# A change to a kernel

A Trainium2 kernel in raw Bass. Each change is traced through the code before it is run; then its result is given, and at the end why.

## The inputs

From the reference program:

~~~python
D_MODEL = 1024
BATCH = 1
SEQ = 512
DEPTH = 1
GRID_W = 64
PLE_DIM = 256
ATT_HEADS = 8
ATT_KV_HEADS = 2
HEAD_DIM = 128
Q_BLOCK = 128
ROPE_THETA = 10000.0
DN_HEADS = 8
DN_DK = 128
DN_DV = 128
CONV_K = 5
CHUNK = 64
EPS = 1e-6
ATT_W = ATT_HEADS * HEAD_DIM
KV_W = ATT_KV_HEADS * HEAD_DIM
DN_KW = DN_HEADS * DN_DK
DN_VW = DN_HEADS * DN_DV
IN_SIZES = (ATT_W, KV_W, KV_W, ATT_W,
            DN_KW, DN_KW, DN_VW, 2 * DN_HEADS, 2 * DN_HEADS, DN_VW,
            D_MODEL, D_MODEL)
IN_W = ATT_W + 2 * KV_W + ATT_W + 2 * DN_KW + DN_VW + 4 * DN_HEADS + DN_VW + 2 * D_MODEL
CTX_LEN = 256
GLA_HEADS = 4
GLA_DK = 64
GLA_DV = 128
GLA_WIDTH = GLA_HEADS * GLA_DV
GATE_RANK = 16
GATE_NORMALIZER = 16.0
POOL_WINDOWS = (2, 4, 8, 16)
POOL_GROUP = 128
POOL_WIDTH = POOL_GROUP * len(POOL_WINDOWS)
MIX_WIDTH = GLA_WIDTH + POOL_WIDTH
Q_COLS = GLA_HEADS * GLA_DK
K_COLS = GLA_HEADS * GLA_DK
V_COLS = GLA_WIDTH
G_COLS = GLA_WIDTH
A_COLS = 2 * GATE_RANK
OFF_K = Q_COLS
def setup_inputs(seed=0):
    out = dict(first_inputs(seed))
    for name, value in second_inputs(seed + 1).items():
        if name != "x":
            out[name + "_2"] = value
    return out
def setup_inputs(seed=0):
    import zlib
    import numpy as np
    out = dict(_drawn_inputs(seed))
    spreads = {}
    factors = {'q_norm': 7.639,
     'k_norm': 8.0,
     'ple_norm': 3.0,
     'norm1_g_2': 3.633,
     'b_decay_2': 3.991,
     'gla_norm_g_2': 23.201,
     'pool_scale_2': 15.747,
     'dn_norm': 5.037,
     'norm_post': 3.817,
     'norm2_g_2': 8.0}
    for name, (base, spread) in spreads.items():
        noise = np.random.default_rng([zlib.crc32(name.encode()), seed]).standard_normal(out[name].shape)
        drawn = base * np.exp(spread * noise) if base else spread * noise
        out[name] = __import__('jax').numpy.asarray(drawn.astype(out[name].dtype))
    for name, factor in factors.items():
        out[name] = (out[name] * factor).astype(out[name].dtype)
    return out
~~~

## The kernel

This version passes the check below. Parts that the changes do not touch are left out, as marked.

~~~python
import itertools
from contextlib import ExitStack
import numpy as np
import concourse.bass as bass
from concourse import mybir
F32 = mybir.dt.float32
U32 = mybir.dt.uint32
ALU = mybir.AluOpType
ACT = mybir.ActivationFunctionType
AXX = mybir.AxisListType.X
P = 128
SEQ, DM = 512, 1024
NT = SEQ // P
KC = DM // P
# ... lines 15 to 24 left out
H2, DK2, DV2 = 4, 64, 128
# ... lines 26 to 37 left out
WC = 256
CK = 64
NCK = SEQ // CK
C_ID, C_ONE, C_EPS = 0, 128, 256
C_SEL = C_EPS + 4
# ... lines 43 to 176 left out
        self.i, self.per, self.at = None, {}, None
# ... lines 178 to 182 left out
    def did(self, ins, sem=None, also=()):
        sem = self.chain if sem is None else sem
        ins.then_inc(sem, 1)
        self.raised[sem] = self.raised.get(sem, 0) + 1
        self.eng.wait_ge(sem, self.value(self.raised, sem))
        for s in also:
            self.raise_(s)
# ... lines 190 to 196 left out
    def need(self, sem, n=1):
        self.followed[sem] = self.followed.get(sem, 0) + n
        self.eng.wait_ge(sem, self.value(self.followed, sem))
# ... lines 200 to 208 left out
        self.at = (dict(self.raised), dict(self.followed))
# ... lines 210 to 212 left out
        for table, before in ((self.raised, self.at[0]), (self.followed, self.at[1])):
# ... lines 214 to 218 left out
def build(nc, a, out, dumps):
    ctx = ExitStack()
    with ctx:
        def sb(name, *shape):
            return ctx.enter_context(nc.sbuf_tensor(name, [P, *shape], F32))
        def sem(name):
            return ctx.enter_context(nc.semaphore(name))
        const = sb("const", C_N)
        ident = const[:, C_ID:C_ID + P]
# ... lines 228 to 238 left out
        fold = const[:, C_SEL:C_SEL + 32]
# ... lines 240 to 246 left out
        ss = small[:, 0:64]
# ... lines 248 to 263 left out
        top = [0]
        def at(off, *shape):
            n = int(np.prod(shape))
            assert off + n <= ARENA, (off, n)
            top[0] = off + n
            v = arena[:, off:off + n]
            if len(shape) == 1:
                return v
            names = "abcde"[:len(shape)]
            return v.rearrange(f"p ({' '.join(names)}) -> p {' '.join(names)}",
                               **{k: s for k, s in zip(names[1:], shape[1:])})
        K = 256
        hT = at(0, KC, SEQ)
        mixT = at(16 * K, KC, SEQ)
        B = 32 * K
# ... lines 279 to 293 left out
        top[0] = B + 76 * K
# ... lines 295 to 325 left out
        top[0] = D + 16 * K
# ... lines 327 to 371 left out
        junk = at(top[0], DM)
        xn = at(B + 16 * K, NT, DM)
# ... lines 374 to 376 left out
        g2T = at(B + 8 * K, H2, SEQ)
        catT = at(B + 16 * K, KC, SEQ)
# ... lines 379 to 385 left out
        la_at = top[0] = top[0] + DM
        la = at(top[0], NT + NTC, 512)
        G = top[0]
        pm = at(G, 2, NT, SEQ)
        top[0] = G + 2048
        kst_at = top[0]
        kst = at(top[0], NT + NTC, 512)
        sq4 = at(top[0], H2, SEQ)
        top[0] -= H2 * SEQ
# ... lines 395 to 402 left out
        scm01, scm23 = at(G, 4, SEQ), at(B + 66 * K, 4, SEQ)
        scm = [scm01[:, n] for n in range(4)] + [scm23[:, n] for n in range(4)]
# ... lines 405 to 413 left out
        zab = at(24 * K, 4, 512)
        rr = zab[:, 0]
        zabs = [at(28 * K, 4, 512)[:, n] for n in range(4)] + [gtrow[:, n * 512:(n + 1) * 512] for n in range(2)]
        x3 = x1
        x3n = at(B, NT, DM)
        h3T = h2T
        rowf = at(B + 16 * K, DM)
        rowg = at(B + 20 * K, DM)
        xg = at(B + 24 * K, 2, DM)
# ... lines 423 to 437 left out
        assert top[0] <= 24 * K
        lshift = at(ARENA - NG - NE, NG + NE)
        xe = at(24 * K, 2, KC, P)
        yb = at(0, 2, DM)
# ... lines 442 to 445 left out
        wout01 = at(top[0], 2, 2, DM)
        lexp = at(top[0], NT, NG + 1)
        pick = at(top[0], NT, 2, NE)
        picked = at(top[0], NT, NE)
        ewt = at(top[0], NT, 2)
        slot_f = at(top[0], NT, 2)
        tmax = at(top[0], 16)
        turns_u = at(top[0], 2).bitcast(U32)
        index = at(top[0], ROUNDS * NP + 4).bitcast(U32)
        y_index = at(top[0], ROUNDS * NP).bitcast(U32)
# ... lines 456 to 462 stand in the diff
        win = [win01[:, 0], win01[:, 1], wslot01[:, :, :].rearrange("p a (c n) -> p (a c) n", n=2 * DE),
               at(Y, KC, 2 * DE), at(B, KC, 2 * DE), at(B + 32 * K, KC, 2 * DE)]
        top[0] = Y + KC * 2 * DE
        wout = [wout01[:, 0], wout01[:, 1], at(top[0], 2, DM), at(top[0], 2, DM)]
        assert top[0] <= after_ygat
        top[0] = after_ygat
        row_f = at(top[0], ROUNDS * NP)
        row_k = at(top[0], ROUNDS * NP)
        tround = at(top[0], NT, 2)
        wout += [at(top[0], 2, DM), at(16 * K, 2, DM)]
        dummy = const[:, 0:DM]
        wout_early = {(0, 0): gtrow[:, :], (0, 1): const[:, C_HEAD:C_HEAD + DM]}
# ... lines 475 to 487 left out
        def end_banks(t):
            return (psv, psv, pss, pss)[t][:, 2 * (t % 2):2 * (t % 2) + 2, :]
        def scratch(name, *shape):
            return nc.dram_tensor(name, list(shape), F32, kind="Internal").ap()
        xn_dram = scratch("xn_dram", SEQ + 1, DM)
        mix_dram = scratch("mix_dram", P * KC * SEQ)
        y_dram = scratch("y_dram", 2 * SEQ + 1, DM)
        x3_dram = scratch("x3_dram", SEQ, DM)
        gs_dram = scratch("gs_dram", 2, DM)
        psv = ctx.enter_context(nc.psum_tensor("psv", [P, 4, 512], F32))
        pss = ctx.enter_context(nc.psum_tensor("pss", [P, 4, 512], F32))
        names = """chain_v chain_s chain_p phase full_v free_v full_s free_s ld_const ld_vecs ld_rope
# ... lines 500 to 505 left out
            sprev_ready sc_ready o2_ready sq2_ready rt2_ready cat_ready x3_raw x3_ready h3_ready lg_ready
            lexp_ready ld_out half_win win_used wout_used ld_gs yb_ready hidT_ready sil_ready hid_ready out_ready picked_ready icol_ready rows_saved first_ready
# ... lines 508 to 534 left out
        slot_of, before, turn_of, last = [], [], [], {}
# ... lines 536 to 546 left out
        at_key = {key: n for n, (key, _, _, _) in enumerate(weights)}
        def slot_view(n):
            _, _, kc, m = weights[n]
# ... lines 550 to 558 left out
        assert FREED == 4 * HALF
# ... lines 560 to 583 left out
                steps.append(("ada_rows", i))
            if i in (5, 19):
                steps.append(("ada_turn", i))
        S_ATT = 2 + 1 + 8 + 4 + 8
        V_TURN = 9 + NT + 1 + 2
        score_job = {}
        for what, i in steps:
# ... lines 591 to 597 stand in the diff
        SEVEN = [("qkv", 0), ("qkv", 2), ("qkv", 4),
                 ("ga", 0), ("ga", 2), ("bra", 0), ("bra", 2),
                 ("dz", 0), ("dz", 2), ("gd", 0), ("gd", 2), ("brd", 0), ("brd", 2),
                 ("wo", 0), ("wo", 2), ("pleg", 0), ("pleg", 2),
                 ("kv2", 0), ("vp2", 0), ("g2", 0), ("qp2", 0)]
        V_ATT = V_TURN + NH * NT
        SEVEN_JOB = [2, 5, 8, V_ATT, V_ATT + 3, V_ATT + 6, V_ATT + 9, V_ON, V_ON + 3, V_ON + 14, V_ON + 17, V_ON + 20, V_ON + 23,
# ... lines 605 to 631 left out
        def chunk(q, x):
            c = NCK - 1 - q if x else q
            return slice(c * CK, (c + 1) * CK)
        HX = [slice(0, CK), slice(CK, P)]
        def off_block(g, x):
            lower = x == g
            i, j = (32, 0) if lower else (0, 32)
            return slice(x * CK + i, x * CK + i + 32), slice(x * CK + j, x * CK + j + 32), j, i
# ... lines 640 to 645 left out
        def spread(v, n=P):
            return v.unsqueeze(2).broadcast_to([P, v.shape[1], n])
        def over(v, m):
            return v.unsqueeze(1).broadcast_to([P, m, v.shape[1]])
        def by4(v):
            return v.rearrange("p (h n) -> p h n", h=4)
        S_DECAY = 191
        S_NORM = 225
# ... lines 654 to 661 left out
        def state_at(d, m2, n):
            if n < 4:
                return swork[:, n % 2, d, m2, :]
# ... lines 665 to 667 left out
            return sprev[:, d, m2, 2 * t + u, :]
        def scale_rows(eng, L, V, g):
            for x in range(2):
                o = inv_N[HX[x], g, :, :]
                b = inv_b[HX[x], g, :]
                rows_ = b.unsqueeze(2).broadcast_to([CK, 32, 32]) if x == g else b.unsqueeze(1).broadcast_to([CK, 32, 32])
# ... lines 674 to 693 left out
        def _(pe):
            L = Lane(pe, None)
            jobs = {"v": 0, "s": 0}
# ... lines 697 to 699 left out
            def bank(r):
                n = jobs[r]
                if n >= 4:
                    pe.wait_ge(s["free_" + r], n - 3)
                jobs[r] += 1
                return banks[r][:, n % 4, :]
# ... lines 706 to 784 left out
            def turn_chunks(v):
# ... lines 786 to 789 left out
                m.then_inc(s["full_s"], 1)
# ... lines 791 to 794 left out
            def ada_rows():
# ... lines 796 to 801 left out
                m.then_inc(s["full_s"], 1)
                used("s", ("ada", ada[0]), ("ada", ada[0] + 1))
                ada[0] += 2
            def ada_turn():
# ... lines 806 to 810 left out
                m.then_inc(s["full_s"], 1)
# ... lines 812 to 819 left out
            m.then_inc(s["full_s"], 1)
# ... lines 821 to 824 left out
            m.then_inc(s["full_s"], 1)
# ... lines 826 to 839 left out
            strips(bank("s"), w, hT, SEQ).then_inc(s["full_s"], 1)
# ... lines 841 to 870 left out
            for what, i in steps:
                h, t = divmod(i, NT)
                if what == "scores":
                    mm(bank("s"), qkT[:, h, t * P:(t + 1) * P], qkT[:, NH + h // (NH // NKV), :], start=True,
                       stop=True).then_inc(s["full_s"], 1)
# ... lines 876 to 882 left out
                elif what == "head":
                    L.need(s["pT_ready"], NT)
                    kv = 1280 + (i // (NH // NKV)) * HD
                    product(bank("s"), [(atok[:, k, kv:kv + HD], pT[:, i % 2, k, :]) for k in range(NT)])\
                        .then_inc(s["full_s"], 1)
# ... lines 888 to 913 left out
            def off_first(n):
# ... lines 915 to 918 left out
                for h in range(NH):
                    for x in range(2):
                        ib, jb, jc, _ = off_block(g, x)
                        m = mm(o[jb, h * 32:(h + 1) * 32], dC[ib, h, jc:jc + 32], TTb[ib, g, q * 8 + h, :], start=True,
                               stop=True)
                m.then_inc(s["full_s"], 1)
            def off_second(n):
# ... lines 926 to 928 left out
                for h in range(NH):
                    for x in range(2):
                        _, jb, _, _ = off_block(g, x)
                        m = mm(o[jb, h * 32:(h + 1) * 32], T32[jb, g, q * 8 + h, :], dZ[jb, h, :], start=True, stop=True)
                m.then_inc(s["full_s"], 1)
# ... lines 934 to 941 left out
            def new_values(n, hg):
# ... lines 943 to 952 left out
                m.then_inc(s["full_s"], 1)
# ... lines 954 to 972 left out
            for j in range(24 + 2):
# ... lines 974 to 992 left out
                if 0 <= i < 16:
# ... lines 994 to 998 left out
                    m.then_inc(s["full_s"], 1)
# ... lines 1000 to 1006 left out
                if j in KK_AT:
                    pe.wait_ge(s["silu_ready"], NH)
                    for q in KK_AT[j]:
# ... lines 1010 to 1014 left out
                        m.then_inc(s["full_s"], 1)
# ... lines 1016 to 1109 left out
            for t in range(NT + NTC):
                mm(bank("s"), a2T[:, t * P:(t + 1) * P], wdec, start=True, stop=True).then_inc(s["full_s"], 1)
            seven(20, h2T, part_c, term_c, by_token=True)
            def decay_sums(n):
                d, m2 = divmod(n, 2)
                col = d * 256 + m2 * P
                for t0, many in ((0, NT), (NT, NTC)):
# ... lines 1117 to 1119 left out
                    m.then_inc(s["full_s"], 1)
            def decay_rests(t):
# ... lines 1122 to 1125 left out
                m.then_inc(s["full_s"], 1)
# ... lines 1127 to 1132 left out
            def pool_out(g):
                L.need(s["mT_ready"])
                mm(bank("s"), wpool[:, g, :], pmTs[:, g, :], start=True, stop=True).then_inc(s["full_s"], 1)
# ... lines 1136 to 1154 left out
            def gate_row(c0):
                o = bank("s")
                for c in range(4):
                    m = mm(o[:, c * P:(c + 1) * P], mod[:, 16 + c0 + c, 0:1].broadcast_to([P, P]), ident,
                           start=True, stop=True)
                m.then_inc(s["full_s"], 1)
            L.need(s["k2_ready"])
            for n in range(12):
# ... lines 1163 to 1168 left out
                if n == 9:
                    pe.wait_ge(s["ld_wrt"], 32)
                    o = bank("s")
                    product(o[:, 0:NG + NE], [(mod[:, 24 + c, 0:1].broadcast_to([P, P]), wrt[:, c, :])
                                              for c in range(KC)]).then_inc(s["full_s"], 1)
                for d in range(2):
                    t, u = chunk_at(d, n)
                    o = bank("v")
                    tok = slice(u * CH2, (u + 1) * CH2)
                    for m2 in range(2):
                        for hh in range(2):
                            h = 2 * m2 + hh
                            m = mm(o[HX[hh], m2 * P:(m2 + 1) * P], kst[tok, t, d * 256 + h * 64:d * 256 + (h + 1) * 64],
                                   v2[tok, t, h * P:(h + 1) * P], start=True, stop=True)
                    m.then_inc(s["full_v"], 1)
                if n % 2 == 0 and n < 2 * H2:
                    m2, d = divmod(n // 2, 2)
# ... lines 1186 to 1188 left out
                    for t in range(NT):
                        tk = slice(t * P, (t + 1) * P)
                        m = [mm(o[hh][:, tk], kb[HX[hh], d, m2, tk], qb[HX[hh], d, m2, tk], start=True, stop=True)
# ... lines 1192 to 1194 left out
            L.need(s["sc_ready"], 2 * H2)
            L.need(s["sprev_ready"])
            for m2 in range(2):
                o = [bank("s"), bank("s")]
                for d in range(2):
                    for hh in range(2):
                        h = 2 * m2 + hh
                        for t in range(NT):
                            tk = slice(t * P, (t + 1) * P)
                            mm(o[hh][:, tk], v2[:, t, h * P:(h + 1) * P], scm[2 * h + d][:, tk],
                               start=(d == 0 and t == 0), stop=False, skip_group_check=True)
                    for c in range(8):
                        ck = slice(c * CH2, (c + 1) * CH2)
                        m = [mm(o[hh][:, ck], sprev[HX[hh], d, m2, c, :], qb[HX[hh], d, m2, ck], start=False,
                                stop=(d == 1 and c == 7), skip_group_check=True) for hh in range(2)]
                for hh in range(2):
                    m[hh].then_inc(s["full_s"], 1)
            products_by["attention", 0] = jobs["s"]
            wo2 = [slot(("wo2", 0)), slot(("wo2", 1))] + wo23
# ... lines 1214 to 1216 left out
                L.need(s["h3_ready"])
                for c in range(KC):
                    if c == KC // 2:
                        L.need(s["half_ready"])
                    m = mm(o[:, 0:NG + NE], h3T[:, c, t * P:(t + 1) * P], wrt[:, c, :], start=(c == 0),
                           stop=(c == KC - 1))
                m.then_inc(s["full_v"], 1)
# ... lines 1224 to 1255 stand in the diff
                if t == NT - 1:
                    used("v", ("wo2", 0), ("wo2", 1))
                turn_x3(t - 1)
                for b in range(2, 4):
                    token_tile("v", wo2[b], t, catT)
                if t == NT - 1:
                    leave_stage(6)
# ... lines 1263 to 1281 left out
            for c0 in (0, 4):
                o = bank("s")
                for c in range(4):
                    m = mm(o[:, c * P:(c + 1) * P], mod[:, 40 + c0 + c, 0:1].broadcast_to([P, P]), ident,
                           start=True, stop=True)
                m.then_inc(s["full_s"], 1)
# ... lines 1288 to 1295 left out
            m.then_inc(s["full_s"], 1)
            def turn_xg(o, k, h):
                for c in range(4):
                    m = tr(o[:, c * P:(c + 1) * P], xg[:, k, h * 4 + c::KC], ident)
                m.then_inc(s["full_v"], 1)
            def first_half(o, k, w, freed, second_half_ready, before):
# ... lines 1302 to 1311 left out
                m.then_inc(s["full_s"], 1)
            def turn_hid(o, k, before):
                for c in range(2):
                    m = tr(o[:, c * P:(c + 1) * P], hid[:, k, c::2], ident)
                    if before and c == 0:
                        m.then_inc(s[before], 1)
                m.then_inc(s["full_s"], 1)
            def second_half(banks_, k, n, before):
                for c0, o in zip((0, 512), banks_):
                    for c in range(2):
                        for x in range(2):
                            m = mm(o[x * CAP:(x + 1) * CAP, :], hidT[:, k, c, x * CAP:(x + 1) * CAP],
                                   wout_home(n, x, c)[:, c0:c0 + 512], start=(c == 0), stop=(c == 1))
                            if before and c0 == c == x == 0:
                                m.then_inc(s[before], 1)
                    m.then_inc(s["full_v"], 1)
            assert jobs["s"] % 4 == S_MOE, jobs["s"]
            v0, s0 = jobs["v"], jobs["s"]
            rounds = rounds_of(pe)
            with pe.Fori(0, rounds) as r:
# ... lines 1332 to 1337 left out
                def sbank():
                    n = s0 + round_s[0]
                    round_s[0] += 1
                    pe.wait_ge(s["free_s"], r * (2 * NP) + (n - 3))
                    return pss[:, n % 4, :]
                def turn_pair(n):
                    k = n % 2
                    pe.wait_ge(s[f"xg_k{k}"], r * (HALF * 16) + 16 * (n // 2 + 1))
                    for h in range(2):
                        turn_xg(vbank(), k, h)
                def first(n, before, between=lambda: None):
# ... lines 1349 to 1413 left out
        def _(sp):
            issued = [0]
            def load(dst, src, name):
                sp.dma_start(dst, src).then_inc(s[name], 16)
            def stream_to(key):
                while True:
                    n = issued[0]
                    k, src, _, _ = weights[n]
# ... lines 1422 to 1428 left out
            def load_win(n, x, part=0, parts=1):
                k = n % RING
                c = slice(part * KC // parts, (part + 1) * KC // parts)
                sp.dma_start(win[2 * k + x][:, c, :], win_src[n, x][:, c, :]).then_inc(s["ld_win", k], 16)
            def load_win_halves(n):
                k = n % RING
                for h, signal in ((0, s["half_win"]), (1, s["ld_win", k])):
                    c = slice(h * KC // 2, (h + 1) * KC // 2)
                    for x in range(2):
                        sp.dma_start(win[2 * k + x][:, c, :], win_src[n, x][:, c, :]).then_inc(signal, 16)
            def load_wout(n, x):
                k = n % RING
                sp.dma_start(wout[2 * k + x], wout_src[n, x]).then_inc(s["ld_wout", k], 16)
            def load_wout_early(x, c):
                sp.dma_start(wout_early[x, c], wout_src[RING, x][:, c, :]).then_inc(s["ld_pm", 0], 16)
            def save(t):
                sp.wait_ge(s["x3_ready"], t + 1)
                sp.dma_start(xn_dram[t * P:(t + 1) * P, :], x3n[:, t, :]).then_inc(s["ld_tile", t], 16)
                sp.dma_start(x3_dram[t * P:(t + 1) * P, :], x3[:, t, :]).then_inc(s["ld_tile", t], 16)
            def third_pair(t):
                sp.wait_ge(s["ld_tile", t], 48)
                sp.wait_ge(s["half_ready"], 2 * NT + NTC + t + 1)
                for x in range(2):
                    load_win(2, x, t, NT)
# ... lines 1453 to 1456 left out
            load(const[:, C_HEAD:], a["c_masks"][:, C_HEAD:], "ld_const")
            load(rope, a["c_rope"], "ld_rope")
            load(qkn[:, 0, :], a["q_norm"].partition_broadcast(P), "ld_rope")
            load(qkn[:, 1, :], a["k_norm"].partition_broadcast(P), "ld_rope")
            load(gpar[:, 0, :], a["a_log"].rearrange("a d h -> a (d h)").partition_broadcast(P), "ld_res")
            load(gpar[:, 1, :], a["dt_bias"].rearrange("a d h -> a (d h)").partition_broadcast(P), "ld_res")
            stream_to(("qkv", 3))
            sp.wait_ge(s["zeroed"], 2)
            load(y_dram[0:2 * SEQ, :].rearrange("(p r) (h n) -> p (r h) n", p=P, h=2),
                 arow.rearrange("p a n -> p (a n)").unsqueeze(1).broadcast_to([P, 16, 2 * WC]), "rows_saved")
# ... lines 1467 to 1469 left out
            for t in range(NTC):
                load(ctxt[:, t, :], a["ctx_2"][0, t * P:(t + 1) * P, :], "ld_ctx")
            load(mixT.rearrange("p c n -> p (c n)"), mix_dram.rearrange("(p n) -> p n", p=P), "mix_kept")
            load(rowv, a["norm_post"].partition_broadcast(P), "ld_res")
            load(rowv2, a["ple_norm"].partition_broadcast(P), "ld_res")
            stream_to(("gd", 3))
            load(pinT, a["p_t"], "ld_p")
            stream_to(("brd", 3))
            for t in range(NT):
                load(x1[:, t, :], a["x"][0, t * P:(t + 1) * P, :], "ld_res")
            load(wa2, a["w_a2"].rearrange("p (c n) -> p c n", n=32), "ld_p")
            stream_to(("vp2", 1))
            await_stage(sp, 4)
            load(bdec, a["b_decay_2"].rearrange("a d k -> a (d k)").partition_broadcast(P), "ld_small")
# ... lines 1484 to 1487 left out
            load(wpool, a["w_pool_2"][0].rearrange("g c d -> c g d"), "ld_small")
# ... lines 1489 to 1491 left out
            for q in range(4):
                for d in range(2):
                    load(wdec[32 * q + RANK * d:32 * q + RANK * (d + 1), d * 256:(d + 1) * 256],
                         a["w_decay_2"][0, d], "ld_small")
            stream_to(("qp2", 1))
            stream_to(("wo2", 1))
# ... lines 1498 to 1502 left out
            load(gsp[:, :, :], gs_dram.rearrange("a (p c) -> p a c", p=P), "ld_gs")
            load(wrt[:, :, 0:4], a["w_router_group_2"][0].rearrange("(c p) n -> p c n", p=P), "ld_wrt")
            load(wrt[:, :, 4:36], a["w_router_expert_2"][0].rearrange("(c p) n -> p c n", p=P), "ld_wrt")
            sp.wait_ge(s["kst_ready"], NT + NTC)
            load(wo23[0], wo23_src[0], "ld_small")
            sp.wait_ge(s["sprev_ready"], 1)
            load(wo23[1], wo23_src[1], "ld_small")
            sp.wait_ge(s["full_s"], products_by["attention", 0])
# ... lines 1511 to 1516 stand in the diff
            r, many = products_by["block", len(weights) - 1]
# ... lines 1518 to 1533 stand in the diff
            for x, c in wout_early:
                load_wout_early(x, c)
            load(rowf, a["final_norm_g_2"].rearrange("(a n) -> a n", a=1).partition_broadcast(P), "ld_rowf")
            sp.wait_ge(s["lexp_ready"], 4)
            sp.wait_ge(s["turns_ready"], 2)
            load_wout(2, 1)
            rounds = rounds_of(sp)
            with sp.Fori(0, rounds) as r:
                def next_win(n):
                    for part in range(pieces[n]):
# ... lines 1544 to 1546 left out
                        else:
                            for x in range(2):
                                load_win(n, x, part, pieces[n])
                def next_wout(n, used):
                    sp.wait_ge(s["wout_used"], r * NP + used)
                    for x in range(2):
                        if n != RING or (x, 0) not in wout_early:
                            load_wout(n, x)
# ... lines 1555 to 1563 left out
                with sp.If(r + 1 < rounds):
                    for x, c in wout_early:
                        load_wout_early(x, c)
                    for k in range(RING):
                        used = max(n for n in range(NP) if n % RING == k) + 1
                        sp.wait_ge(s["win_used"], r * FREED + freed_by[used - 1])
                        for part in range(pieces[k]):
                            for x in range(2):
                                load_win(k, x, part, pieces[k])
# ... lines 1573 to 1576 left out
            def x3_again(t):
                sp.dma_start(x3[:, t, :], x3_dram[t * P:(t + 1) * P, :]).then_inc(s["ld_tile", t], 16)
# ... lines 1579 to 1582 left out
            for t in READ:
                if t in READ[2:]:
                    x3_again(t)
                for k in range(2):
                    sp.dma_start(ygat[:, k, t, :], y_dram[k * SEQ + t * P:k * SEQ + (t + 1) * P, :])\
                        .then_inc(s["ld_tile", t], 16)
            for n, t in enumerate(END):
                sp.wait_ge(s["out_ready"], n + 1)
                sp.dma_start(out[0, t * P:(t + 1) * P, :], x3[:, t, :]).then_inc(s["ld_out"], 16)
# ... lines 1592 to 1595 left out
        def _(act):
            L = Lane(act, s["chain_s"])
            seen = [0]
            A = nc.scalar.activation
            def full():
                L.need(s["full_s"])
                seen[0] += 1
                return pss[:, (seen[0] - 1) % 4, :]
            def evict(dst, n, sig, func=ACT.Copy, **kw):
                b = full()
# ... lines 1606 to 1608 left out
                L.did(A(dst, src, func, **kw), s[sig] if sig else None, [s["free_s"]])
# ... lines 1610 to 1613 left out
            def ada_rows():
                b = full()
                if not ada[0]:
                    act.wait_ge(s["rows_saved"], 16)
# ... lines 1618 to 1754 left out
            def off_first(n):
                g, _ = step_of(n)
                b = full()
                for x in range(2):
                    _, jb, _, _ = off_block(g, x)
                    L.did(A(dZ[jb, :, :], b[jb, 0:256].rearrange("p (h n) -> p h n", h=NH), ACT.Copy),
                          s["z_ready"] if x else None, [s["free_s"]] if x else [])
            def off_second(n):
                g, _ = step_of(n)
                act.wait_ge(s["tte_ready"], n + 1)
                b = full()
                for x in range(2):
                    _, jb, _, ic = off_block(g, x)
# ... lines 1768 to 1869 left out
            for t in range(NT):
                for c0 in (0, 512):
                    evict(et[:, t, c0:c0 + 512], 512, None)
            for t in range(NT):
                b = full()
                L.did(A(x1T[:, 4:8, t * P:(t + 1) * P], by4(b), ACT.Copy), None, [s["half_ready"], s["free_s"]])
# ... lines 1876 to 1886 left out
            def gated_squares(t):
                L.did(A(mo[:, t, :], et[:, t, :], ACT.Square, accum_out=ss[:, t:t + 1]), s["sums_ready"])
# ... lines 1889 to 1897 left out
            for t in range(NT):
                act.wait_ge(s["x1_ready"], NT + t + 1)
                L.did(A(sg[:, NT - 1, :], x1[:, t, :], ACT.Square, accum_out=ss[:, 32 + t:33 + t]))
                if t < 2:
                    context_value(t)
            L.did(A(ss[:, 32:32 + NT], ss[:, 32:32 + NT], ACT.Sqrt, bias=eps, scale=1.0 / DM), s["rs_out"])
# ... lines 1904 to 1909 left out
            corner_of(17, None, ACT.Copy, corner_c)
# ... lines 1911 to 1915 left out
            corner_of(18, None, ACT.Copy, corner_c)
# ... lines 1917 to 1924 left out
            L.need(s["full_s"], NT + NTC)
            seen[0] += NT + NTC
# ... lines 1927 to 1929 left out
            corner_of(20, None, ACT.Copy, corner_c)
            L.did(A(ss[:, 60:61], eps, ACT.Exp))
            act.sem_inc(s["phase"])
            for n in range(4):
                d, m2 = divmod(n, 2)
                if n == 2:
                    act.wait_ge(s["la_ready"], 4)
                    for j in range(2):
                        evict(q2T[:, j, :], SEQ, "k2_ready", ACT.Copy, scale=DK2 ** -0.5)
                b = full()
# ... lines 1940 to 1944 left out
                L.did(A(dec2[:, d, m2, 0:8], ends, ACT.Exp, scale=1.0 / GATE_NORM), s["bexp_ready"], [s["free_s"]])
                b = full()
                ends = b[:, 0:CTX].rearrange("p (c i) -> p c i", i=CH2)[:, :, CH2 - 1 if d == 0 else 0]
                L.did(A(dec2[:, d, m2, 8:12], ends, ACT.Exp, scale=1.0 / GATE_NORM), s["bexp_ready"], [s["free_s"]])
            for t in STATES:
                evict(kst[:, t, :], 512, "kexp_ready", ACT.Exp, scale=1.0 / GATE_NORM)
            L.did(A(ss[:, 60:61], eps, ACT.Sqrt))
            for g in range(4):
                b = full()
                L.did(A(catT[:, 4 + g, :], b, ACT.Copy, scale=cols[:, V_PS + g:V_PS + g + 1]), s["cat_ready"], [s["free_s"]])
            for c0 in (0, 512):
# ... lines 1956 to 1968 stand in the diff
                    turned(h3T, t - 1, gain[:, 16:24], None)
                if t == NT - 1:
                    turned(h3T, t, gain[:, 16:24], None)
                root(ss[:, t:t + 1])
            L.need(s["lg_ready"])
            L.did(A(lexp, lexp, ACT.Exp), s["lexp_ready"])
            for c0 in (0, 512):
                evict(rowg[:, c0:c0 + 512], 512, "lexp_ready")
            b = full()
            L.did(A(row_f[:, NP:], b[:, NP:ROUNDS * NP], ACT.Copy), s["lexp_ready"], [s["free_s"]])
            q0 = seen[0]
            def silu_of(k, job):
                L.need(s["full_s"])
                L.need(s["sil_used"])
                L.did(A(sil[:, k, :], pss[:, (q0 + job) % 4, 0:DE], ACT.Silu), None, [s["sil_ready"]])
            def hid_turned(k, job):
                L.need(s["full_s"])
                L.did(A(hidT[:, k, :, :], pss[:, (q0 + job) % 4, 0:2 * P].rearrange("p (c n) -> p c n", c=2),
                        ACT.Copy), None, [s["hidT_ready"], s["free_s"]])
            raised = {s["sil_ready"]: NP, s["hidT_ready"]: NP, s["free_s"]: NP, s["chain_s"]: 2 * NP, s["mask_kept"]: 1}
            followed = {s["full_s"]: 2 * NP, s["sil_used"]: NP, s["mask_turned"]: 1}
            rounds = rounds_of(act)
            with act.Fori(0, rounds) as r:
# ... lines 1992 to 2000 left out
                L.did(A(mask_t.rearrange("p t n -> p (t n)"), pss[:, q0 % 4, :], ACT.Copy), s["mask_kept"])
# ... lines 2002 to 2006 left out
            def root_of(n):
# ... lines 2008 to 2011 left out
                else:
                    act.wait_ge(s["x3_ready"], NT + n + 1 - sum(u in FOLDED for u in END[:n]))
                    x = x3[:, t, :]
                L.did(A(ygat[:, 0, t, :], x, ACT.Square, accum_out=ss[:, t:t + 1]), s["sq_ready"])
                L.did(A(ss[:, t:t + 1], ss[:, t:t + 1], ACT.Sqrt, bias=eps, scale=1.0 / DM), s["rs_out"])
            root_of(0)
            for t in FOLDED:
                act.wait_ge(s["ld_tile", t], 96)
                for k in range(2):
                    ins = A(ygat[:, k, t, :], ygat[:, k, t, :], ACT.Copy, scale=ewt[:, t, k:k + 1])
# ... lines 2022 to 2025 left out
        def _(pool):
# ... lines 2027 to 2037 left out
            def diagonal(n):
# ... lines 2039 to 2042 left out
                src = TT32[:, g, q * 8:(q + 1) * 8, :].unsqueeze(2).broadcast_to([P, NH, 2, 32])
                m = diag32.rearrange("p (a n) -> p a n", a=2).unsqueeze(1).broadcast_to([P, NH, 2, 32])
# ... lines 2045 to 2104 left out
            pool.wait_ge(s["full_s"], score_job[6 * NT - 1] + 1)
# ... lines 2106 to 2190 left out
            def gather(k, rows_):
                nc.gpsimd.indirect_dma_start(
                    xg[:, k, :], None, xn_dram, bass.IndirectOffsetOnAxis(rows_, 0),
                    bounds_check=SEQ, oob_is_err=False).then_inc(s[f"xg_k{k}"], 16)
# ... lines 2195 to 2207 left out
            pool.wait_ge(s["rows_saved"], 16 * 2)
# ... lines 2209 to 2247 left out
            for k in range(2):
                pool.wait_ge(s[f"xg_k{k}"], last * 16 + 32)
                pool.wait_ge(s[f"st_y{k}"], last * 16 + (32 - 16 * k))
        @block.vector
        def _(dve):
            L = Lane(dve, s["chain_v"])
            seen = [0]
            V = nc.vector
            def full():
                L.need(s["full_v"])
                seen[0] += 1
                return psv[:, (seen[0] - 1) % 4, :]
# ... lines 2260 to 2262 left out
            def squares(v, dst, j):
                L.did(V.tensor_tensor_reduce(j, v, v, 1.0, 0.0, ALU.mult, ALU.add, dst))
# ... lines 2265 to 2268 left out
            def mul(o, x, y, *sig):
                L.did(V.tensor_tensor(o, x, y, ALU.mult), *sig)
# ... lines 2271 to 2377 left out
            for i in range(NH * NT + 1):
                if i < NH * NT:
                    dve.wait_ge(s["full_s"], score_job[i] + 1)
# ... lines 2381 to 2704 left out
            L.did(V.reciprocal(ss[:, 32:32 + NT], ss[:, 32:32 + NT]))
# ... lines 2706 to 2717 left out
            for c0, n in ((0, SEQ), (SEQ, CTX)):
                b = full()
                L.did(V.tensor_copy(a2T[:, c0:c0 + n], b[:, 0:n]), s["a2_ready"], [s["free_v"]])
# ... lines 2721 to 2725 left out
            for t in range(NT + NTC):
                dve.wait_ge(s["full_s"], S_DECAY + t + 1)
                add(la[:, t, :], pss[:, (S_DECAY + t) % 4, :], bdec, None, [s["free_s"]])
# ... lines 2729 to 2738 left out
            def decayed(n):
                d, m2 = divmod(n, 2)
                L.need(s["bexp_ready"], 2)
                mul(qb[:, d, m2, :], q2T[:, m2, :], eb[:, n % 2, :])
                mul(kb[:, d, m2, :], k2T[:, m2, :], enb[:, n % 2, :], s["qb_ready"])
            def pooled(g):
                L.did(V.tensor_copy(pmTs[:, g, :], full()), s["mT_ready"], [s["free_v"]])
            def state_keys(t):
                L.need(s["kexp_ready"])
                kv = kst[:, t, :].rearrange("p (d n) -> p d n", d=2)
                mul(kv, kv, k2[:, t, :].unsqueeze(1).broadcast_to([P, 2, 256]), s["kst_ready"])
# ... lines 2750 to 2763 left out
            for n in range(12):
                for d in range(2):
                    b = full()
# ... lines 2767 to 2770 left out
                    ins = [V.scalar_tensor_tensor(state_at(d, m2, n + 1), state_at(d, m2, n), dec2[:, d, m2, c:c + 1],
                                                  b[:, m2 * P:(m2 + 1) * P], ALU.mult, ALU.add) for m2 in range(2)]
# ... lines 2773 to 2777 left out
                if n % 2 == 0 and n < 2 * H2:
                    m2, d = divmod(n // 2, 2)
                    for hh in range(2):
                        b = full()
                        mul(by4(scm[2 * (2 * m2 + hh) + d]), by4(b), over(blk[d], 4), s["sc_ready"], [s["free_v"]])
            L.raise_(s["sprev_ready"])
            for h in range(H2):
                L.need(s["rt2_ready"])
# ... lines 2786 to 2795 stand in the diff
                turned(h3T, t, gain[:, 16:24], None, "h3_ready")
            def logits(t):
                b = full()
# ... lines 2799 to 2805 stand in the diff
                    if t and b2 == 2:
                        turned_x3(t - 1)
                    cs = slice(b2 * WC, (b2 + 1) * WC)
                    b = full()
                    mul(tmp, b[:, 0:WC], gtrow[:, cs], s["free_v"])
                    add(x1[:, t, cs], x1[:, t, cs], tmp, s["x3_raw"] if b2 == 3 else None)
                if t == NT - 1:
# ... lines 2813 to 2815 left out
                if t < NT - 1:
                    norm(t)
                    scale(x3n[:, t, :], x3[:, t, :], ss[:, t:t + 1], s["x3_ready"])
            turned_x3(NT - 1)
            norm(NT - 1)
            scale(x3n[:, NT - 1, :], x3[:, NT - 1, :], ss[:, NT - 1:NT], s["x3_ready"])
            iota = const[:, C_IOTA:C_IOTA + NE]
            rev = const[:, C_REV:C_REV + EPG]
            L.did(V.tensor_copy(ycol, spare.broadcast_to([P, 2])), s["index_ready"])
            scale(rthr, iota[:, 1:ROUNDS], float(CAP))
            logits(NT - 1)
            def along(v, m):
                return v.unsqueeze(2).broadcast_to([P, v.shape[1], m])
            def first_largest(hot, at_, v, most, tmp):
# ... lines 2830 to 2832 left out
                mul(tmp, tmp, over(rev[:, 0:n], NT))
                L.did(V.tensor_reduce(at_, tmp, AXX, ALU.max))
                L.did(V.tensor_tensor(hot, tmp, along(at_, n), ALU.is_ge))
            gmax, gat, e1, e2, at1, at2, den, _ = [rcol[:, k, :] for k in range(8)]
            ghot = rgrp[:, 1]
            first_largest(ghot, gat, lg[:, :, 0:NG], gmax, rgrp[:, 0])
            ghot_e = ghot.unsqueeze(3).broadcast_to([P, NT, NG, EPG])
            by_group = rexp.rearrange("p t (g e) -> p t g e", g=NG)
            mul(by_group, lg[:, :, 4:36].rearrange("p t (g e) -> p t g e", g=NG), ghot_e)
# ... lines 2842 to 2846 left out
            L.did(V.tensor_tensor(lexp[:, :, NG], e2, e1, ALU.subtract), s["lg_ready"])
            for k in range(2):
                o = pick[:, :, k, :].rearrange("p t (g e) -> p t g e", g=NG)
                mul(o, ghot_e, rhot[:, k].unsqueeze(2).broadcast_to([P, NT, NG, EPG]))
# ... lines 2851 to 2855 left out
            mul(rtok, pick, const[:, C_TOK:C_TOK + 2 * NT].rearrange("p (t k) -> p t k", k=2).unsqueeze(3)
                .broadcast_to([P, NT, 2, NE]))
# ... lines 2858 to 2861 left out
            L.did(V.reciprocal(ewt[:, :, 0], den))
            mul(ewt[:, :, 1], ewt[:, :, 0], e)
            b = full()
            place = b[:, 0:NT * NE].rearrange("p (t n) -> p t n", t=NT).unsqueeze(2).broadcast_to([P, NT, 2, NE])
            mul(rplace, pick, place)
# ... lines 2867 to 2876 left out
            first_round = slice(0, NP)
            b = full()
# ... lines 2879 to 2987 left out
~~~

## The check

Each version is built for the chip and then run in the instruction-level simulator with its race detector on. The run must end, and the outputs must be finite and agree with the reference within bounds. A version can fail by a data race, a semaphore race, a deadlock, NaN or inf, wrong values, a read of memory that it has not written, or a refusal by the build. The simulator fills memory that was never written with NaN and refuses most reads of bytes that still belong to an earlier tile.

## Change 1, to the kernel above

~~~diff
--- before.py
+++ after.py
@@ -456,7 +456,7 @@
         icol = at(top[0], 2).bitcast(U32)
         ycol = at(top[0], 2).bitcast(U32)
         zero = arow[:, 0, 0:P]
-        ygat = at(top[0], 2, NT, DM)
+        ygat = at(131 * K, 2, NT, DM)
         Y = top[0] - 2 * NT * DM
         after_ygat = top[0]
         tok_at = at(0, NT, 2, ROUNDS, NE)
@@ -591,7 +591,7 @@
             if what == "scores":
                 score_job[i] = S_ATT + len(score_job) + sum(w in ("head", "ada_rows", "ada_turn", "gate")
                                                             for w, _ in steps[:steps.index((what, i))])
-        S_MOE = 0
+        S_MOE = 1
         KK_AT = {8: (0, 1), 9: (2, 3)}
         V_CONV = V_TURN + NH * NT + 12
         V_ON = V_CONV + 24 + 3 + (NCK - 1) * 10 + 2
@@ -1224,32 +1224,43 @@
             def turn_x3(t):
                 L.need(s["x3_raw"])
                 turn_features(x3[:, t, :])
+            first = [bank("v") for _ in range(4)]
+            def pooled_part(b):
+                for c in range(4, KC):
+                    mm(first[b][:, 0:WC], catT[:, c, 0:P], wo2[b][:, c, :], start=(c == 4), stop=False)
+            def spread_first():
+                L.need(s["o2_ready"])
+                assert jobs["s"] == S_NORM, jobs["s"]
+                o = bank("s")
+                for h in range(H2):
+                    m = mm(o[:, h * P:(h + 1) * P], ident[:, 32 * h:32 * h + 1].broadcast_to([P, P]), rr[:, 0:P],
+                           start=True, stop=True)
+                m.then_inc(s["full_s"], 1)
+            def spread_others():
+                L.need(s["o2_ready"])
+                for h in range(H2):
+                    hq = slice(h * 32, (h + 1) * 32)
+                    mm(bank("s")[:, 0:SEQ - P], fold[hq, 0:1].broadcast_to([32, P]), rr[hq, P:SEQ], start=True, stop=True)\
+                        .then_inc(s["full_s"], 1)
+            L.need(s["cat_ready"], 4)
+            for b in range(2):
+                pooled_part(b)
             L.need(s["sq2_ready"], H2)
             o = bank("s")
             for h in range(H2):
                 m = mm(o[h * 32:(h + 1) * 32, :], ones[:, 0:32], sq4[:, h, :], start=True, stop=True)
             m.then_inc(s["full_s"], 1)
-            first = [bank("v") for _ in range(4)]
+            pooled_part(2)
+            spread_first()
+            pooled_part(3)
+            L.need(s["cat_ready"])
             for b in range(4):
-                for c in range(4, KC):
-                    mm(first[b][:, 0:WC], catT[:, c, 0:P], wo2[b][:, c, :], start=(c == 4), stop=False)
-                if b == 1:
-                    L.need(s["o2_ready"])
-                    assert jobs["s"] == S_NORM, jobs["s"]
-                    for h in range(H2):
-                        hq = slice(h * 32, (h + 1) * 32)
-                        mm(bank("s"), fold[hq, 0:1].broadcast_to([32, P]), rr[hq, :], start=True, stop=True)\
-                            .then_inc(s["full_s"], 1)
-            L.need(s["cat_ready"], 4)
-            for c in range(2):
-                L.need(s["cat_ready"])
-                for b in range(4):
-                    mm(first[b][:, 0:WC], catT[:, c, 0:P], wo2[b][:, c, :], start=False, stop=False)
-            L.need(s["cat_ready"], 2)
-            for b in range(4):
-                for c in range(2, 4):
+                for c in range(4):
                     m = mm(first[b][:, 0:WC], catT[:, c, 0:P], wo2[b][:, c, :], start=False, stop=(c == 3))
                 m.then_inc(s["full_v"], 1)
+                if b == 1:
+                    spread_others()
+            L.need(s["cat_ready"], H2)
             for t in range(1, NT):
                 for b in range(2):
                     token_tile("v", wo2[b], t, catT)
@@ -1511,6 +1522,9 @@
             for x in range(2):
                 load_win(0, x)
             load_wout(2, 0)
+            sp.wait_ge(s["full_s"], S_NORM)
+            for x in range(2):
+                load_wout(1, x)
             for t in range(NT - 1):
                 save(t)
                 third_pair(t)
@@ -1518,16 +1532,11 @@
             sp.wait_ge(s["full_" + r], many)
             load_win(1, 0)
             await_stage(sp, 6)
+            load_win(1, 1)
             for x in range(2):
                 load_wout(0, x)
+            load(xn_dram[SEQ:, :].rearrange("o (p n) -> (o p) n", p=KC), zero[0:KC, :], "rows_saved")
             save(NT - 1)
-            load(xn_dram[SEQ:, :].rearrange("o (p n) -> (o p) n", p=KC), zero[0:KC, :], "rows_saved")
-            load_win(1, 1)
-            for x in range(2):
-                load_wout(1, x)
-            sp.wait_ge(s["lg_ready"], 1)
-            for k in range(2):
-                sp.wait_ge(s[f"xg_k{k}"], 16)
             third_pair(NT - 1)
             for k in range(2):
                 sp.wait_ge(s[f"st_y{k}"], 16)
@@ -1956,13 +1965,15 @@
                 evict(gtrow[:, c0:c0 + 512], 512, None)
             evict(lshift, NG + NE, None)
             L.need(s["qb_ready"], 4)
-            for h in range(H2):
-                b = full()
-                L.did(A(sq4[:, h, :], b, ACT.Square), s["sq2_ready"])
-                L.did(A(catT[:, h, :], b, ACT.Copy), s["rt2_ready"], [s["free_s"]])
+            for m2 in range(2):
+                both = [(2 * m2 + n, full()) for n in range(2)]
+                for h, b in both:
+                    L.did(A(sq4[:, h, :], b, ACT.Square), s["sq2_ready"])
+                for h, b in both:
+                    L.did(A(catT[:, h, :], b, ACT.Copy), s["rt2_ready"], [s["free_s"]])
             evict(rr, SEQ, "rt2_ready", ACT.Sqrt, bias=eps, scale=1.0 / DV2)
-            L.need(s["full_s"], H2)
-            seen[0] += H2
+            L.need(s["full_s"], H2 + 1)
+            seen[0] += H2 + 1
             act.sem_inc(s["phase"])
             for t in range(NT):
                 if t:
@@ -2786,10 +2797,17 @@
                 o = catT[:, h, :]
                 L.did(V.scalar_tensor_tensor(o, o, cols[:, V_GLA:V_GLA + 1], g2T[:, h, :], ALU.mult, ALU.mult))
             L.need(s["rt2_ready"])
-            L.did(V.reciprocal(rr, rr), s["o2_ready"])
+            def roots_of(c0, c1):
+                L.did(V.reciprocal(rr[:, c0:c1], rr[:, c0:c1]), s["o2_ready"])
+            roots_of(0, P)
+            dve.wait_ge(s["full_s"], S_NORM + 1)
+            o = catT[:, 0:H2, 0:P]
+            mul(o, o, by4(pss[:, S_NORM % 4, :]), s["cat_ready"], [s["free_s"]])
+            roots_of(P, SEQ)
             for h in range(H2):
-                dve.wait_ge(s["full_s"], S_NORM + H2)
-                mul(catT[:, h, :], catT[:, h, :], pss[:, (S_NORM + h) % 4, :], s["cat_ready"], [s["free_s"]])
+                dve.wait_ge(s["full_s"], S_NORM + 1 + h + 1)
+                o = catT[:, h, P:SEQ]
+                mul(o, o, pss[:, (S_NORM + 1 + h) % 4, 0:SEQ - P], s["cat_ready"], [s["free_s"]])
             L.did(V.memset(zero, 0.0))
             tmp = scm01[:, 0, 0:WC]
             def turned_x3(t):
@@ -2799,7 +2817,7 @@
                 L.did(V.scalar_tensor_tensor(lg[:, t, :], b[:, 0:NG + NE], ss[:, t:t + 1], lshift, ALU.mult, ALU.add),
                       s["free_v"])
             def norm(t):
-                squares(x3[:, t, :], ss[:, t:t + 1], scm01[:, 2:4, :].rearrange("p a n -> p (a n)"))
+                squares(x3[:, t, :], ss[:, t:t + 1], zab[:, 2:4].rearrange("p a n -> p (a n)"))
                 inv_root(ss[:, t:t + 1], DM)
             for t in range(NT):
                 for b2 in range(4):
~~~

### Trace

1. The hunks in order.
 - `ygat` moves to `131 * K`; `Y`, `win[3]`, `wout[2]`, `wout[3]` and `after_ygat` follow.
 - `S_MOE` goes 0 to 1.
 - PE output projection: `first` banks taken earlier, `pooled_part`, `spread_first`, `spread_others`, new `cat_ready` counts.
 - SP: `load_wout(1, x)` after `full_s >= S_NORM`; `load_win(1, 1)` and the zero row before `save(NT - 1)`; waits on `lg_ready` and `xg_k` removed.
 - ACT: squares of a pair before its copies; the skip is `H2 + 1`.
 - DVE: reciprocal and product split at column 128.
 - `norm` scratch goes from `scm01[:, 2:4]` to `zab[:, 2:4]`.

2. Space, in units of K = 256 words. `ygat` has 2·4·1024 = 8192 words = 32K, so 131K to 163K, and `Y = 131K`. `hid[:, k, c::2]` with two 128-wide turns gives DE = 256. Thus `win[3]` is 131K to 147K, `wout[2]` 147K to 155K, `wout[3]` 155K to 163K. `assert top[0] <= after_ygat` compares 163K with 163K and holds. The numbers before `icol` and the value of ARENA are left out, so overlap with the index tables and the total cannot be formed.

3. Which attention buffers can the early loads hit? `la` takes 12K and ends at G; `scm01` is G to G+8K; `kst` G+8K to G+20K; `sq4` G+20K to G+28K. G's number is left out. `tmp = scm01[:, 0, 0:WC]` takes G to G+1K and stays live through the x3 loop. If G were 130K, `tmp` would end exactly at 131K, the new start. That fits the odd constant but is not printed, so this remains a residual risk. The old scratch would then be 134K to 138K, inside `win[3]`, and its move matches the earlier load.

4. Is `wout(1)` loaded too early over `sq4`, `kst` or `scm`? PE takes the sq4 bank as job 224 and then asserts `jobs["s"] == S_NORM` (225). `full_s >= 225` therefore means the sq4 product is complete. MATMULs start and complete in program order (the Trainium skill, "TensorE: Matmul & The Clock Gate"), so reads of `kst`, `scm` and `sprev` are complete as well. ACT's writes of `sq4` precede through `sq2_ready`. DVE's writes precede through `kst_ready` and `sc_ready`. `wo23` stays live until stage 6; its addresses are left out.

5. `norm` scratch: `zab` is 24K to 32K, and `zab[:, 2:4]` is words 7168 to 8191, or 28K to 32K. `rr` is `zab[:, 0]`, 24K to 26K; `x3n` starts at 32K; `wout[7]` is 16K to 24K. `xe` covers 24K to 32K but serves the expert rounds, after routing that depends on the last norm. `zabs` on 28K belongs to the earlier block. The shape is 2·512 = 1024 = DM, and the scratch is written as junk only. No printed live reader meets it.

6. PE and the banks of `pss`. Job 224 (bank 0) is the sum; 225 (bank 1) is `spread_first`; 226 to 229 (banks 2, 3, 0, 1) are `spread_others`. `bank` waits `free_s >= n - 3`: job 228 waits for 225, which the `rr` evict raises as it frees bank 0. Job 229 waits for 226, which the first DVE product raises as it frees bank 1. PE has already passed the fifth `cat_ready` from that product, so there is no cycle.

7. Does the extra job shift everything after it? Jobs end at 230 here, then four from `turn_x3`, two gate rows and one more make 237, and 237 % 4 = 1 = `S_MOE`. Before it was 236 % 4 = 0. ACT skips `H2 + 1` = 5 jobs and sets `seen` to 230, so its next `full()` reads bank 2, where PE's job 230 goes. Closed.

8. Values of `spread_first`: the stationary operand is `ident` column 32h broadcast to 128, so every output partition gets `rr[32h, 0:128]`. All 128 partitions of `rr` were written by the `rr` evict from four 32-row outputs. Four `start=True` products in one bank clear each other's bits; does that lose data? The bits are cleared, not the data, and each product is a single matmul with disjoint columns (the Trainium skill, "PSUM — Partial Sum Buffer"). `by4(pss[:, 1, :])` is [128, 4, 128], matching `catT[:, 0:H2, 0:P]`; one input is in PSUM and the output is fp32 SBUF. Legal. The others write 384 columns and DVE reads `0:SEQ - P` = 384 into `P:SEQ`. Exact.

9. The split of `rr`. DVE inverts columns 0:128 and raises `o2_ready` to 1; PE needs 1, reads only 0:128, and raises `full_s` to 226 for DVE's `wait_ge(S_NORM + 1)`. DVE then inverts 128:512 and raises `o2_ready` to 2, PE's second need. For h=0 DVE waits 227 and reads bank 226 % 4 = 2; for h=3 it waits 230 and reads bank 1. Every index matches.

10. `cat_ready`: ACT raises 4 for chunks 4 to 7, then DVE raises 1 and 4, nine in all. PE needs 4, 1 and H2, nine. Before the t=0 products only columns 0:P are read, all four heads of which the fifth increment covers. Tokens 1 to 3 wait for nine. DVE's `did` also waits on this shared semaphore by its lane's count. Whether that count includes ACT's four hangs on left-out lines; an early `free_s` would matter most for job 229. However, PE reaches job 229 only after the separate need of the fifth `cat_ready`, which the multiply itself increments on completion. That closes the bank-1 reuse whatever the lane count.

11. For later banks, job 230 (`turn_x3`) needs `free_s >= 227` and reuses bank 2. PE has by then passed `L.need(s["cat_ready"], H2)`, so all DVE products are complete. Closed.

12. `first` takes four `psv` banks before `sq2_ready`. DVE's state loop frees them, and PE has already needed `sc_ready` eight times and `sprev_ready`. Each bank keeps one open group: start at c=4, stop at c=3. Nothing else touches those banks meanwhile. `wo2` is obtained before, and `cat_ready` 4 now explicitly covers chunks 4 to 7.

13. ACT pair order: PE raises both heads of a pair without waiting on ACT between them, so two `full()` calls cannot block. Banks are freed only by the copies, after both reads. PE needs `sq2_ready` H2 and DVE needs `rt2_ready` per head, and head order is kept. No deadlock.

14. The SP zero row reads `zero`, written by `V.memset(zero, 0.0)`. SP has passed `save(2)`, which waits `x3_ready >= 3`, raised by DVE after the memset's own wait. Written and ordered. `rows_saved` still totals 32 for Pool. Whether Pool separately waits on the tile saves is left out; issue order alone did not give the save's completion here (the Trainium skill, "DMA: Bandwidth & Descriptors"), so moving the row removes no real guarantee.

15. Removed waits: `third_pair(3)` still waits `ld_tile` 48 before overwriting `x3n` tile 3 (44K to 48K), and `half_ready` 14. `win[5]` part 3 is 76K to 80K. `xg` is 56K to 64K, untouched by it. A router scratch at 76K to 80K would be unprotected, but its address is left out.

16. Weighing: all printed counters, banks and shapes agree. The riskiest new access is `load_wout(1, x)` over the old attention area, closed for PE readers by `full_s >= S_NORM`. What remains is hidden addresses: `tmp`, `wo23` and router scratch, where an overlap without an order would be a data race. The forecast is a pass.

Verdict before the run: it passes the check (chance of passing: 77 in 100).

### Result

The version failed with a semaphore race.

~~~text
SemaphoreRace: DVE (I-12566) increments semaphore 107:free_s from 226 to 227 and is not ordered after PE (I-4901)'s wait for it >= 226, which can be met by Activation (I-8848) (incremented it to 225) and also by this update: on hardware the wait may pass after either.
~~~

## Trying a fix

The message sets DVE's increment of `free_s` to 227 against PE's wait for 226, in job 229, where `bank` waits n - 3. That wait counts ACT's 225 (the `rr` evict) and DVE's 226 (the first product). DVE's 227, after head 0 of the split product, needs only job 226. It is ordered neither after PE's wait nor after ACT's increment: `did` raises `rt2_ready`, which DVE follows, and likely raises `free_s` afterwards. The split is what set this off: formerly DVE awaited all four spreads. The repair orders ACT's 225 before DVE's first release: DVE waits for `free_s` at `S_NORM` there.

~~~diff
--- before.py
+++ after.py
@@ -2802,4 +2802,5 @@
             roots_of(0, P)
             dve.wait_ge(s["full_s"], S_NORM + 1)
+            dve.wait_ge(s["free_s"], S_NORM)
             o = catT[:, 0:H2, 0:P]
             mul(o, o, by4(pss[:, S_NORM % 4, :]), s["cat_ready"], [s["free_s"]])
~~~

Job 224 is freed as count 225, so the new wait is met by ACT's evict alone, and ACT needs nothing from DVE's product: no deadlock follows. All of DVE's later releases then come after ACT's 225 and after one another, which orders 227 for job 229. No count or address changes. The remaining risk is a second fault hidden behind this one, chiefly the early loads over addresses that are left out. A pass is likelier than not. Chance of passing: 77 in 100.

The patched version passed the check.

The run confirms that holding DVE for ACT's release closes the race, with no deadlock and no second fault in the simulator; the patched version was not run on a chip. It cures the ordering and keeps the change, giving up only the chance for DVE's first product to start before that release. A `free_s` wait for `S_NORM` in PE's `spread_first`, before its `full_s` signal, would also supply the order by the same rule; that form was not run.

## Why change 1 failed

An increment that a wait for at least a count did not count is safe when it is ordered after that wait, or after the increments that the wait counted. Before the change the first leg held: `dve.wait_ge(s["full_s"], S_NORM + H2)` let no product start until PE had passed the bank waits of all four spreads. The new thresholds, `S_NORM + 1` and `S_NORM + 1 + h + 1`, let DVE raise `free_s` before PE has passed its last bank waits, so that leg is gone. The repair supplies the second leg.

By the code, both banks are free whichever engine's raise comes last: `rt2_ready` follows ACT's read of bank 0, and PE has needed the first product's `cat_ready`.

The trace in hindsight. Step 6 went wrong: "job 228 waits for 225, which the `rr` evict raises", and 226 "which the first DVE product raises". It gave each value a fixed owner without checking that ACT's increment precedes DVE's. The printed `did` puts the `also` raises after the signal that releases DVE; the body of `raise_` is left out, but the message names ACT's 225 as an increment that DVE's raise can stand in for.

Step 10 argued that bank 1 is safe to reuse through `cat_ready`. That holds for the data, but it does not order ACT's raise of `free_s`. Step 16's "all printed counters, banks and shapes agree" was a count, not an ordering.

The overlaps left open in steps 3 and 15 concern addresses that the repair does not alter, and the patched version passed the check. Step 5 also names a buffer wrongly: the printed `wout` list has six entries, so the one at 16K to 24K is `wout[5]`, not `wout[7]`; its address range is right, and the slip has no part in the failure.

To carry over. When a change lets one engine start earlier and two engines raise the same counting semaphore, check that the second engine's increment is ordered after each wait that does not count it, or after the increments of the first engine that the wait counts. The signal attached to the first engine's instruction does not by itself order a raise that comes after it. Look for waits with a high threshold that the change replaced by a lower one.
